# A change to a kernel

A Trainium2 kernel in raw Bass. Each change is traced through the code before it is run; then its result is given, and at the end why.

## The inputs

From the reference program:

~~~python
D_MODEL = 1024
BATCH = 1
SEQ = 512
DEPTH = 2
GRID_W = 64
CTX_LEN = 256
F32 = jnp.float32
EPS = 1e-6
NEG = -1e30
N_MOD = 9
FFN_RESIDUAL = 0.5
D_FF = 256 * math.ceil(8 * D_MODEL / 3 / 256)
HEAD_DIM = 64
A_Q_HEADS = D_MODEL // (2 * HEAD_DIM)
A_KV_HEADS = max(1, A_Q_HEADS // 4)
WINDOW = 128
BLOCK = 128
ROPE_BASE = 10000.0
R_DIM = 64
R_HEADS = D_MODEL // (2 * R_DIM)
R_CHUNK = 128
R_MIN_EXP = 5.0
A_Q_W = A_Q_HEADS * HEAD_DIM
A_KV_W = A_KV_HEADS * HEAD_DIM
R_W = R_HEADS * R_DIM
Q_WIDTHS = (A_Q_W, R_W, R_W)
KV_WIDTHS = (A_KV_W, A_KV_W, R_W, R_W)
Q_SIDE = sum(Q_WIDTHS)
IN_W = Q_SIDE + sum(KV_WIDTHS)
MIX_W = A_Q_W + R_W
HY_EMB = 33
HY_ORDER = 64
HY_SHORT = 3
HY_MAX_DECAY = math.log(1e-2) / 0.3
HY_MIN_DECAY = math.log(1e-2) / 1.5
N_EVEN = (DEPTH + 1) // 2
N_ODD = DEPTH // 2
kernel_name = 'hybrid_swa_retention_hyena_prefix_dit'
_drawn_inputs = setup_inputs
def setup_inputs(seed: int = 0) -> dict:
    key = jax.random.key(seed)
    ks = iter(jax.random.split(key, 32))
    D = D_MODEL
    def nrm(shape, s):
        return jax.random.normal(next(ks), shape, F32) * s
    expo = jnp.arange(R_HEADS, dtype=F32) + R_MIN_EXP
    decay0 = jnp.log(2.0 ** expo - 1.0)
    return {
        'x': nrm((BATCH, SEQ, D), 1.0),
        'c': nrm((BATCH, D), 1.0),
        'ctx': nrm((BATCH, CTX_LEN, D), 1.0),
        'c_ctx': nrm((D,), 1.0),
        'w_mod': nrm((DEPTH, D, N_MOD * D), 0.5 * D ** -0.5),
        'b_mod': nrm((DEPTH, N_MOD * D), 0.02),
        'norm_pre': 1.0 + nrm((DEPTH, 3, D), 0.02),
        'norm_post': 1.0 + nrm((DEPTH, 3, D), 0.02),
        'ffn_gate': nrm((DEPTH, 2, D, D_FF), D ** -0.5),
        'ffn_up': nrm((DEPTH, 2, D, D_FF), D ** -0.5),
        'ffn_down': nrm((DEPTH, 2, D_FF, D), D_FF ** -0.5),
        'mix_w_in': nrm((N_EVEN, D, IN_W), D ** -0.5),
        'attn_sink': nrm((N_EVEN, A_Q_HEADS), 0.5),
        'ret_decay': decay0 + nrm((N_EVEN, 2, R_HEADS), 0.1),
        'mix_w_out': nrm((N_EVEN, MIX_W, D), MIX_W ** -0.5),
        'hy_w_in': nrm((N_ODD, D, 3 * D), D ** -0.5),
        'hy_b_in': nrm((N_ODD, 3 * D), 0.02),
        'hy_short_w': nrm((N_ODD, HY_SHORT, 3 * D), HY_SHORT ** -0.5),
        'hy_short_b': nrm((N_ODD, 3 * D), 0.02),
        'hy_f0': nrm((N_ODD, HY_EMB, HY_ORDER), HY_EMB ** -0.5),
        'hy_fb0': nrm((N_ODD, HY_ORDER), 0.1),
        'hy_f1': nrm((N_ODD, HY_ORDER, HY_ORDER), HY_ORDER ** -0.5),
        'hy_fb1': nrm((N_ODD, HY_ORDER), 0.1),
        'hy_f2': nrm((N_ODD, HY_ORDER, HY_ORDER), HY_ORDER ** -0.5),
        'hy_fb2': nrm((N_ODD, HY_ORDER), 0.1),
        'hy_f3': nrm((N_ODD, HY_ORDER, 2 * D), 0.05 * HY_ORDER ** -0.5),
        'hy_freq': 1.0 + nrm((N_ODD, HY_ORDER), 0.02),
        'hy_bias': nrm((N_ODD, D), 1.0),
        'hy_w_out': nrm((N_ODD, D, D), D ** -0.5),
    }
def setup_inputs(seed=0):
    import zlib
    import numpy as np
    out = dict(_drawn_inputs(seed))
    spreads = {}
    factors = {'norm_pre': 3.172,
     'norm_post': 5.307,
     'attn_sink': 64.0,
     'hy_b_in': 6.024,
     'hy_short_b': 5.597,
     'hy_fb0': 4.56,
     'hy_fb1': 4.791,
     'hy_fb2': 2.941,
     'hy_freq': 8.0}
    for name, (base, spread) in spreads.items():
        noise = np.random.default_rng([zlib.crc32(name.encode()), seed]).standard_normal(out[name].shape)
        drawn = base * np.exp(spread * noise) if base else spread * noise
        out[name] = jnp.asarray(drawn.astype(out[name].dtype))
    for name, factor in factors.items():
        out[name] = (out[name] * factor).astype(out[name].dtype)
    return out
~~~

## The kernel

This version passes the check below. Parts that the changes do not touch are left out, as marked.

~~~python
from contextlib import ExitStack
import math
import numpy as np
import concourse.bass as bass
from concourse import mybir
F32 = mybir.dt.float32
F32R = mybir.dt.float32r
ALU = mybir.AluOpType
ACT = mybir.ActivationFunctionType
AX = mybir.AxisListType
P = 128
D = 1024
KT = D // P
# ... lines 14 to 20 left out
HEADS = 8
# ... lines 22 to 53 left out
SLOTS = make_slots()
LAST_SLOT = {t: s for s, (_, ts, _) in enumerate(SLOTS) for t in ts}
FIRST_SLOT = {t: s for s, (_, ts, _) in reversed(list(enumerate(SLOTS))) for t in ts}
SLOT_START = {s: t for t, s in FIRST_SLOT.items()}
PARTIAL = [s for s, (_, ts, _) in enumerate(SLOTS) if LAST_SLOT[ts[-1]] > s]
ROT_SLOTS = [s for s, (kind, _, _) in enumerate(SLOTS) if kind == "rot"]
VAL_SLOTS = [s for s, (kind, _, _) in enumerate(SLOTS) if kind in ("val", "val_ctx")]
COPY_SLOTS = [s for s, (kind, _, _) in enumerate(SLOTS) if kind != "rot"]
# ... lines 62 to 71 stand in the diff
def conv_bank(d):
    return BANKS + d if d < HALF else d - HALF
def out_bank(d, p):
    return BANKS + d if d < HALF else p % BANKS
def hy_block(n):
    return divmod(n, 2) if n < 16 else (n - 16, 2)
# ... lines 78 to 81 left out
def window(p):
    t, n = divmod(p, 4)
    lo, hi = max(n - 1, 0), min(n + 2, SEQ // P)
    return t, n, lo, hi, (hi - lo) * P + CTX
def stepped(eng, n, body, unrolled=False):
# ... lines 87 to 90 left out
    elif n > 2:
# ... lines 92 to 104 left out
        self.after = after
# ... lines 106 to 110 left out
def build(nc, io):
# ... lines 112 to 118 left out
    for which, half0, half1 in [(0, Mods(2, 0, 2, 6), Mods(8, 0, 1, 4, 1, {0: (8, 0)})), (0, None, None)]:
# ... lines 120 to 127 left out
    for which, half0, half1 in [(1, None, Mods(12, 1, 0, 4)), (2, Mods(16, 1, 4, 5, after=1), None)]:
# ... lines 129 to 145 left out
    with ExitStack() as ctx:
# ... lines 147 to 150 left out
        with ExitStack() as r:
# ... lines 152 to 158 left out
            bias_row = r.enter_context(nc.sbuf_tensor("bias_row", [P, D], F32))
# ... lines 160 to 184 left out
        prod = sb("prod", [P, 2, SEQ])
        square = sb("square", [P, 2, SEQ])
# ... lines 187 to 189 left out
        full = sb("full", [P, 2, SEQ])
        rinv_wide = full[:, 0, :].rearrange("p (t c) -> p t c", t=4)
        c_ctx_row = full[:].rearrange("p a c -> p (a c)")
# ... lines 193 to 210 left out
        with region():
# ... lines 212 to 217 left out
            silu = square
            mod_raw = rb("mod_raw", [P, RING, 1024])
            c_row = rb("c_row", [P, D])
# ... lines 221 to 255 left out
        with region():
# ... lines 257 to 260 left out
            f3 = rb("f3", [P, D])
            dft_f = rb("dft_f", [P, 2, 2, 2, P])
            taps = [taps0, taps1]
        with region():
            x0 = rb("x0", [P, KT, SEQ])
            u_t = rb("u_t", [P, KT, SEQ])
            u = rb("u", [P, 4, D])
            hy_cols = rb("hy_cols", [P, 5, 24])
            zp = rb("zp", [P, 2, SEQ + 2])
            dft = rb("dft", [P, 2, 4, P])
            idft = rb("idft", [P, 4, HB])
            spectrum0 = rb("spectrum0", [P, 2, 4, 512])
            with region():
                short = rb("short", [P, 2, SEQ])
# ... lines 275 to 285 stand in the diff
        def sums_in(bank, tiles, col=0):
            return psum[:, bank, col * SUM_W:(col + tiles) * SUM_W].rearrange("p (t w) -> p t w", w=SUM_W)[:, :, 0]
        CTX_STAT, CTX_RBC = 6, 7
        ctx_wide = mod_row[:].rearrange("p (t c) -> p t c", t=2)
        raw_landed = [sem(f"raw_landed{i}") for i in range(RING)]
        hi_split, lo_split, block_done, result_read = map(sem, ("hi_split", "lo_split", "block_done", "result_read"))
# ... lines 292 to 309 left out
        wide2 = full[:, 1, :].rearrange("p (t c) -> p t c", t=4)
# ... lines 311 to 343 left out
        weighed = [square[:, 0, :], square[:, 1, :], sumsq[:, :], aq[:, 3, :]]
# ... lines 345 to 355 left out
        uf_sum, uf_ready, product_step, yf_ready = map(sem, ("uf_sum", "uf_ready", "product_step", "yf_ready"))
# ... lines 357 to 361 left out
        def _(sp):
# ... lines 363 to 381 left out
            def store_filter(some):
                for n in some:
                    c, d = divmod(n, 3)
# ... lines 385 to 425 left out
        def _(pe):
# ... lines 427 to 454 left out
            def make_taps(pairs):
                pe.wait_ge(f3_landed, 16)
                pe.wait_ge(hid_ready, 3)
                for q in pairs:
                    c, t = divmod(q, 4)
# ... lines 460 to 528 left out
            def down(s, T, tiles, beside=lambda i: None, bank_of_sums=None):
# ... lines 530 to 532 left out
                def step(i, last):
                    for dd in range(2):
# ... lines 535 to 537 left out
                        for half in range(2):
# ... lines 539 to 542 left out
                            if bank_of_sums and half and d:
# ... lines 544 to 546 left out
                                stat(square[:, 1 - dd, :], T, d == 1, False, bank_of_sums).then_inc(square_used, 1)
# ... lines 548 to 569 left out
            def early_sums(s, part):
                sum2, sum3, _, _ = gain_buffers(s)
                if part == 0:
                    pe.wait_ge(square_used, KT * at["norm"] + KT - 1)
                    stat(sumsq, SEQ, True, False, STAT)
                elif part == 1:
# ... lines 576 to 579 left out
            def fused_norm(s):
# ... lines 581 to 585 left out
                stat(square[:, 1, :], SEQ, False, True, STAT).then_inc(square_used, 1)
# ... lines 587 to 598 left out
            def norm_sums(T, own, bank=STAT):
# ... lines 600 to 606 left out
                for d in range(added, KT):
                    pe.wait_ge(square_ready, KT * n + d + 1)
                    stat(square[:, d % 2, :], T, d == 0, d == KT - 1, bank).then_inc(square_used, 1)
# ... lines 610 to 689 left out
            def mixer_first():
                at["h"] += 2 * KT
                for n, tile in enumerate(FIRST):
# ... lines 693 to 704 left out
                    if n == 0:
                        pe.wait_ge(square_ready, KT * at["norm"] + KT)
                        stat(square[:, 1, :], CTX, False, True, CTX_STAT).then_inc(square_used, 1)
# ... lines 708 to 750 left out
            def mixer_second():
# ... lines 752 to 773 left out
                def post(s):
                    kind = SLOTS[s][0]
# ... lines 776 to 783 left out
                for s in range(len(SLOTS)):
# ... lines 785 to 793 left out
                    if s == 0:
                        pe.wait_ge(v_copied, 1)
                        value_turn(lambda t: sumsq[:, t * P:t * P + P], 6, 4)
                        value_turn(lambda t: prod[:, 1, t * P:t * P + P], 7, 2).then_inc(v_turned, 1)
# ... lines 798 to 943 left out
            def hyena():
# ... lines 945 to 969 left out
                def forward(c, j):
                    if (c, j) == (0, 0):
                        pe.wait_ge(waves_loaded, 16 * 2)
                    pe.wait_ge(u_ready, HALF * (c + 1))
                    for m in range(4):
                        n = 8 * c + 4 * j + m
                        if n >= 2:
                            pe.wait_ge(uf_ready, n - 1)
# ... lines 978 to 981 left out
                def back(c, i):
                    if i == 0:
                        if c == 0:
                            pe.wait_ge(uf_ready, 16)
# ... lines 986 to 988 left out
                    for part in range(2):
                        pe.wait_ge(yf_ready, 4 * c + 2 * i + part + 1)
# ... lines 991 to 1030 left out
        def _(act):
# ... lines 1032 to 1115 left out
            def square_x(src, T, base, tiles=range(KT)):
                n0 = KT * at["norm"]
                for d in tiles:
                    if base is not None:
                        act.wait_ge(x_ready, base + d + 1)
                    if n0 + d >= 2:
                        act.wait_ge(square_used, n0 + d - 1)
                    act.activation(square[:, d % 2, 0:T], src[:, d, 0:T], ACT.Square).then_inc(square_ready, 1)
            def norm(T, added=False, bank=STAT):
# ... lines 1125 to 1130 left out
                act.activation(rms[:, 0:T // P], sums_in(bank, T // P), ACT.Sqrt, bias=eps[:, 0:1],
                               scale=1.0 / D).then_inc(rms_ready, 1)
# ... lines 1133 to 1138 left out
            def adaln_tile(T, layer, i, who, hi, d):
# ... lines 1140 to 1142 left out
                act.activation(hi[:, d, 0:T], prod[:, d % 2, 0:T], ACT.Identity, bias=bias, scale=scale).then_inc(h_hi_ready, 1)
                if d >= 2:
                    act.wait_ge(h_ready, c0 + d - 1)
                act.activation(full[:, d % 2, 0:T], prod[:, d % 2, 0:T], ACT.Identity, bias=bias, scale=scale).then_inc(full_ready, 1)
# ... lines 1147 to 1230 left out
            def z_copy(r, bank):
                if r >= 2:
                    act.wait_ge(roped, r - 1)
                act.activation(full[:, r % 2, :], psum[:, bank, :], ACT.Copy).then_inc(z_copied, 1)
            def mixer_first():
# ... lines 1236 to 1249 left out
                def beside(n):
                    if n == 0:
                        norm(CTX, False, CTX_STAT)
                    elif n in (1, 2, 3):
                        square_ctx((range(2), range(2, 5), range(5, KT))[n - 1])
                    elif n == 4:
                        norm(CTX, True, CTX_STAT)
                    elif n in (6, 7):
# ... lines 1258 to 1296 left out
            def weigh_keys(t):
                if t == 0:
                    act.wait_ge(v_ready, ALL_VAL)
                elif t == 1:
# ... lines 1301 to 1317 left out
            def mixer_second():
                def value_out(s):
                    act.wait_ge(v_turned, val_index(s) + 1)
                    kind, tiles, _ = SLOTS[s]
                    c = (tiles[0] - RV[0]) * P
                    if kind == "val":
# ... lines 1324 to 1361 left out
            def retention():
                last = PAIRS_QK - 1
                def squares(t):
# ... lines 1365 to 1367 left out
                    act.activation(prod[:, 0, :], psum[:, BANK_OUT, :], ACT.Copy)
                    act.activation(full[:, 0, :], psum[:, BANK_OUT, :], ACT.Square).then_inc(osq_ready, 1)
                def rows_out(t):
# ... lines 1371 to 1373 left out
                    elif t >= 2:
# ... lines 1375 to 1382 left out
                def ret_out(t):
                    act.wait_ge(oval_ready, t + 1)
                    act.activation(h_hi[:, 4 + t, :], full[:, 0, :], ACT.Copy).then_inc(ret_hi_ready, 1)
# ... lines 1386 to 1421 left out
            def project(s, gain):
                n0, p0 = KT * at["norm"], at["p"]
                warm_root()
                for d in range(KT):
# ... lines 1426 to 1431 left out
                    act.activation(square[:, d % 2, :], y[:, d, :], ACT.Square).then_inc(square_ready, 1)
# ... lines 1433 to 1441 left out
            def hyena():
                adaln_in(SEQ, 1, 1, 0, h_hi)
                act.wait_ge(side_loaded, 16 * 5)
                act.wait_ge(padded, 1)
                def turned(d):
                    act.wait_ge(u_turned, d + 1)
                    act.activation(u[:, :, d * P:d * P + P], psum[:, 6 + d % 2, :].rearrange("p (t c) -> p t c", t=4),
# ... lines 1449 to 1454 stand in the diff
                        act.wait_ge(uf_sum, n + 1)
                        act.activation(u_f[c][:, j, m, :], psum[:, 4 + n % 2, :], ACT.Copy).then_inc(uf_ready, 1)
                for n in range(24):
                    b = hy_in.first + n
                    if n < 2:
                        split_hi(b + 4, 0, 1024)
                    elif n >= 4:
                        split_ahead(b)
                    d, kind = hy_block(n)
                    col = (8, 16, 0)[kind] + d
                    act.wait_ge(block_done, RING + b + 1)
                    if n >= 2:
                        act.wait_ge(conv_done, n - 1)
                    act.activation(zp[:, n % 2, 1:SEQ + 1], psum[:, at["p"] % 4, :], ACT.Identity,
                                   bias=hy_cols[:, 0, col:col + 1]).then_inc(z_ready, 1)
                    at["p"] += 1
# ... lines 1471 to 1476 stand in the diff
                    if n in TURN_AT:
                        turned(TURN_AT.index(n))
                    if n in FORWARD_AT:
                        spectrum(*FORWARD_AT[n])
                act.wait_ge(block_done, RING + hy_in.first + 24)
                for d in range(KT):
                    act.wait_ge(g_ready, d + 1)
                    act.activation(h_hi[:, d, :], x0[:, d, :], ACT.Copy).then_inc(g_hi_ready, 1)
# ... lines 1485 to 1489 left out
        def _(dve):
# ... lines 1491 to 1497 left out
            def split_lo(b0, i, cols):
                slot = b0 % RING
                dve.wait_ge(hi_split, b0 + 4 * i + 1)
                ins = dve.tensor_tensor(w_lo[:, slot, 0:cols], raw[:, slot, 0:cols], w_hi[:, slot, 0:cols].bitcast(F32),
                                        ALU.subtract)
# ... lines 1503 to 1511 left out
            def mod_finish(g, layer, v):
                dve.wait_ge(mod_turned, g + 1)
                turned = psum[:, MODT, 0:256].rearrange("p (h j c) -> p c j h", h=2, j=4)
                for who in range(2):
                    dst = mod[:, layer, bass.ds(v, 1), who, :].rearrange("p o (j h) -> p (o j) h", h=2)
                    bias = b_mod[:, layer, bass.ds(v, 1), :].rearrange("p o (j h) -> p (o j) h", h=2)
                    ins = dve.tensor_tensor(dst, turned[:, who], bias, ALU.add)
# ... lines 1519 to 1530 left out
            def mod_keep(mods, i):
                v, who = mods.at(i)
                dve.wait_ge(mod_used, KT * (mods.first + i) + RING + KT)
                dve.tensor_tensor(mod[:, mods.layer, bass.ds(v, 1), who, :], mod_cols[:].rearrange("p (o k) -> p o k", o=1),
                                  b_mod[:, mods.layer, bass.ds(v, 1), :], ALU.add).then_inc(mod_ready, 1)
            def keep_before(s, i):
# ... lines 1537 to 1540 left out
                elif pending:
# ... lines 1542 to 1549 left out
            def make_taps(some):
                for n in some:
                    q, half = divmod(n, 2)
                    c, t = divmod(q, 4)
# ... lines 1554 to 1557 left out
            def add_bias(c):
# ... lines 1559 to 1561 left out
                dve.tensor_tensor(taps[c][0:1, POS_TILES // 2, :], taps[c][0:1, POS_TILES // 2, :],
                                  bias_row[0:1, c * 512:c * 512 + 512], ALU.add).then_inc(bias_in, 1)
            def make_part(n):
# ... lines 1565 to 1570 left out
                dve.tensor_tensor(made[:, d, 2 * ri, :], even, odd, ALU.add)
                if ri == 0:
                    ins = dve.tensor_tensor(made[:, d, 1, :], even, odd, ALU.subtract)
                else:
                    ins = dve.scalar_tensor_tensor(made[:, d, 3, :], even, -1.0, odd, ALU.mult, ALU.add)
                ins.then_inc(filt_ready, 1)
            def gain_pre(layer, i):
                dve.wait_ge(mod_ready, MODS_FOR[layer, i, SCALE])
                for who in range(2 if (layer, i) < (0, 2) else 1):
                    ins = dve.scalar_tensor_tensor(gain_in[:, layer, i, who, :], mod[:, layer, 3 * i + SCALE, who, :], 1.0,
                                                   g_pre[:, layer, i, :], ALU.add, ALU.mult)
# ... lines 1582 to 1588 left out
            def hidden(layer):
# ... lines 1590 to 1597 left out
                seq(dve.tensor_scalar(a[:, :], psum[:, 0, :], fb[:, layer:layer + 1], fb[:, 3:4],
                                      ALU.add, ALU.mult))
                seq(dve.tensor_scalar(k, a[:, :], 1.0 / two_pi, magic, ALU.mult, ALU.add))
                seq(dve.tensor_scalar(k, k, magic, None, ALU.subtract))
                for c in (c1, c2, c3):
                    seq(dve.scalar_tensor_tensor(a[:, :], k, -c, a[:, :], ALU.mult, ALU.add))
                dve.tensor_scalar(a[:, :], a[:, :], -edge, edge, ALU.max, ALU.min).then_inc(hid_arg, 1)
            def gate_up(s, T, beside=lambda i, j: None):
                nonlocal pending
                b0, p0, f0 = s.first, at["p"], at["f"]
                def step(i, last):
                    for j in range(2):
                        if s.quad and isinstance(i, int) and i == 0:
                            ahead(s, i, 4 + j, last)
                        elif not (s is ffns[0][0] and isinstance(i, int) and (i, j) == (0, 0)):
# ... lines 1613 to 1617 left out
                        ins = dve.tensor_tensor(prod[:, j, 0:T], psum[:, bank, 0:T], silu[:, j, 0:T], ALU.mult)
# ... lines 1619 to 1622 left out
                        dve.tensor_tensor(act_lo[:, fl, 0:T], prod[:, j:j + 1, 0:T], act_hi[:, fl, 0:T].bitcast(F32),
                                          ALU.subtract).then_inc(act_ready, 1)
# ... lines 1625 to 1630 left out
            def add_square(n, T, d):
                dve.wait_ge(square_ready, n + 1)
                dve.wait_ge(square_used, n)
                if d == 0:
                    dve.tensor_copy(sumsq[:, 0:T], square[:, 0, 0:T]).then_inc(square_used, 1)
                    return
                dve.tensor_tensor(sumsq[:, 0:T], sumsq[:, 0:T], square[:, d % 2, 0:T], ALU.add).then_inc(square_used, 1)
            def gained(s, d, gain):
# ... lines 1639 to 1642 left out
                if 0 < d < KT - 1:
# ... lines 1644 to 1646 left out
                    dve.tensor_tensor(sum3, sum3, slots[d % 2], ALU.add).then_inc(gain_sums, 1)
                    dve.wait_ge(gain_sums, g0 + 3 * d - 1)
                    dve.tensor_tensor(sum2, sum2, cross, ALU.add).then_inc(gain_sums, 1)
            def fused_norm(s, gain, layer, i):
                n, f, s0, xr, c0 = at["norm"], at["fused"], at["step"], at["xr"], KT * at["pre"]
                t0, t1, t2 = small[:, 3, :], small[:, 4, :], small[:, 5, :]
# ... lines 1653 to 1655 left out
                seq(dve.tensor_tensor(t0, sums_in(GAIN_STAT, 4, 4), rinv[:, :], ALU.mult))
                seq(dve.scalar_tensor_tensor(t1, sums_in(GAIN_STAT, 4), 2.0, t0, ALU.mult, ALU.add))
                seq(dve.scalar_tensor_tensor(t2, t1, 1.0 / D, rinv[:, :], ALU.mult, ALU.mult))
                dve.tensor_tensor(kept_ms, kept_ms, t2, ALU.add).then_inc(ms_ready, 1)
                s0 = at["step"]
                def scaled(d):
                    dve.tensor_tensor(square[:, d % 2, :], y[:, d, :], psum[:, RBC, :], ALU.mult).then_inc(dve_step, 1)
# ... lines 1663 to 1668 left out
                for d in range(KT):
                    dve.wait_ge(dve_step, s0 + d + 1)
                    dve.scalar_tensor_tensor(x[:, d, :], square[:, d % 2, :], gain[:, d:d + 1], x[:, d, :],
                                             ALU.mult, ALU.add).then_inc(x_ready, 1)
# ... lines 1673 to 1679 left out
                    dve.tensor_tensor(prod[:, d % 2, :], x[:, d, :], psum[:, RBC2, :], ALU.mult).then_inc(norm_ready, 1)
# ... lines 1681 to 1687 left out
            def low(e, c0):
                dve.wait_ge(h_hi_ready, c0 + e + 1)
                dve.wait_ge(full_ready, c0 + e + 1)
                dve.tensor_tensor(h_lo[:, e, :], full[:, e % 2, :], h_hi[:, e, :].bitcast(F32), ALU.subtract).then_inc(h_ready, 1)
# ... lines 1692 to 1694 left out
            def down(s, T, final, beside=lambda i, j: None, gain=None, middle=lambda: None, far=False):
# ... lines 1696 to 1701 left out
                def step(i, last):
                    for dd in range(2):
# ... lines 1704 to 1714 left out
                        else:
                            ins = dve.tensor_tensor(dst, src, dst, ALU.add)
# ... lines 1717 to 1720 left out
                            if not far and not (last and dd):
                                dve.wait_ge(square_ready, n + 1)
                                dve.wait_ge(square_used, n)
                                dve.tensor_tensor(sumsq[:, 0:T], sumsq[:, 0:T], square[:, dd, 0:T],
                                                  ALU.add).then_inc(square_used, 1)
# ... lines 1726 to 1755 left out
            def adaln_tile(src, T, hi, lo, rinv_all, d):
                c0 = KT * at["pre"]
                if d < KT:
                    out, in0 = prod[:, d % 2, 0:T], src[:, d, 0:T]
# ... lines 1760 to 1762 left out
                if d >= 1:
# ... lines 1764 to 1766 left out
                    dve.tensor_tensor(lo[:, e, 0:T], full[:, e % 2, 0:T], hi[:, e, 0:T].bitcast(F32),
                                      ALU.subtract).then_inc(h_ready, 1)
            def adaln_out(dst, T, layer, i, who):
                s0, xr = at["step"], at["xr"]
                hold = [full[:, 0, 0:T], full[:, 1, 0:T], prod[:, 0, 0:T]]
                for d in range(KT + 1):
# ... lines 1773 to 1776 left out
                    if d:
                        e = d - 1
                        dve.wait_ge(dve_step, s0 + e + 1)
                        dve.scalar_tensor_tensor(dst[:, e, 0:T], hold[e % 3],
                                                 gain_out[:, layer, i, who, e:e + 1], dst[:, e, 0:T],
                                                 ALU.mult, ALU.add).then_inc(x_ready, 1)
# ... lines 1783 to 1811 left out
            def add_kept(n, d, T, src):
# ... lines 1813 to 1816 left out
                else:
                    dve.tensor_tensor(sumsq[:, 0:T], sumsq[:, 0:T], src, ALU.add).then_inc(square_used, 1)
            def post_tile(dst, T, who, d, bank):
                seq(dve.tensor_tensor(y[:, d, 0:T], y[:, d, 0:T], psum[:, bank, 0:T], ALU.mult))
                dve.scalar_tensor_tensor(dst[:, d, 0:T], y[:, d, 0:T], gain_out[:, 0, 0, who, d:d + 1], dst[:, d, 0:T],
                                         ALU.mult, ALU.add).then_inc(x_ready, 1)
# ... lines 1823 to 1921 left out
            def log_sigmoid():
# ... lines 1923 to 1931 left out
                for k in range(8, 0, -1):
                    seq(dve.scalar_tensor_tensor(ls[:, 2, :], ls[:, 2, :], 1.0 / (2 * k + 1), ls[:, 5, :], ALU.add, ALU.mult))
                seq(dve.scalar_tensor_tensor(ls[:, 3, :], ls[:, 2, :], 1.0, ls[:, 4, :], ALU.add, ALU.mult))
                seq(dve.tensor_scalar(ls[:, 0, :], ret[:, :], 0.0, None, ALU.min))
                seq(dve.scalar_tensor_tensor(log_decay[:, :], ls[:, 3, :], -2.0, ls[:, 0, :], ALU.mult, ALU.add))
                seq(dve.tensor_scalar(log_decay[:, HEADS:n], log_decay[:, HEADS:n], -1.0, None, ALU.mult))
                seq(dve.tensor_scalar(neg_sink, sink[:, :], -1.0, None, ALU.mult))
            def rotate(tile, r):
# ... lines 1940 to 1944 left out
                dve.tensor_tensor(prod[:, r % 2, :], full[:, r % 2, :], rope[:, 0, :], ALU.mult).then_inc(dve_step, 1)
                at["step"] += 1
                dve.wait_ge(swap_landed[r % 2], 64 * (r // 2 + 1))
                seq(dve.tensor_tensor(square[:, r % 2, :], square[:, r % 2, :], rope[:, 1, :], ALU.mult))
                if tile in AK:
                    for g in range(2):
                        for half in range(2):
                            src, dst = slice(HEAD * g, HEAD * g + HEAD), slice(HEAD * half, HEAD * half + HEAD)
                            ins = dve.tensor_tensor(ak[dst, g, 0:SEQ], prod[src, r % 2, :], square[src, r % 2, :], ALU.add)
                else:
                    dst = aq[:, tile, :] if tile in AQ else rk[:, tile - RK[0], 0:SEQ] if tile in RK else rq[:, tile - RQ[0], :]
                    ins = dve.tensor_tensor(dst, prod[:, r % 2, :], square[:, r % 2, :], ALU.add)
                ins.then_inc(roped, 1)
            def mixer_first():
# ... lines 1959 to 1971 left out
                def ctx_in_lo(tiles):
                    for d in tiles:
                        dve.wait_ge(h_hi_ready, c0 + d + 1)
                        dve.tensor_tensor(hc_lo[:, d, :], y[:, d, CTX:SEQ], hc_hi[:, d, :].bitcast(F32),
                                          ALU.subtract).then_inc(h_ready, 1)
                def beside(n):
                    if n == 0:
                        norm_root(CTX, ctx_wide)
                    elif n in (1, 2, 3):
                        dve.wait_ge(rbc_ready, at["norm"])
                        ctx_out((range(2), range(2, 5), range(5, KT))[n - 1])
                    elif n == 4:
                        norm_root(CTX, ctx_wide)
                    elif n == 6:
                        dve.wait_ge(rbc_ready, at["norm"])
                        ctx_in(range(KT))
                    elif n == 7:
                        ctx_in_lo(range(KT))
                for n, tile in enumerate(FIRST):
# ... lines 1991 to 1995 left out
                    if tile in AV:
# ... lines 1997 to 1999 left out
                        dve.tensor_copy(prod[:, 1, 0:CTX], psum[:, (bank + 1) % 4, 0:CTX]).then_inc(result_read, 1)
# ... lines 2001 to 2003 left out
                    elif tile in RG:
# ... lines 2005 to 2007 left out
                    elif tile in AK:
# ... lines 2009 to 2028 left out
            def take(p):
# ... lines 2030 to 2036 left out
                dve.scalar_tensor_tensor(probs[:, i, :, 0:own], psum[:, BANK_OWN:BANK_OWN + 2, 0:own], QK_SCALE,
                                         mask[:, m:m + own].unsqueeze(1).to_broadcast([P, 2, own]), ALU.mult,
                                         ALU.add).then_inc(banks_read, 1)
# ... lines 2040 to 2043 left out
                dve.tensor_tensor(stats[:, i, 4:6], stats[:, i, 2:4], sink[:, 2 * t:2 * t + 2], ALU.add).then_inc(scores_read, 1)
            def recip(p):
                i = 1 - p % 2
                dve.wait_ge(exp_ready, p + 1)
                seq(dve.tensor_tensor(stats[:, i, 0:2], stats[:, i, 4:6], stats[:, i, 6:8], ALU.add))
                dve.reciprocal(stats[:, i, 0:2], stats[:, i, 0:2]).then_inc(rsum_ready, 1)
            def zone_of():
# ... lines 2051 to 2053 left out
                held = vfb0[:].rearrange("p j a d c -> p (j a d c)")[:, 0:HEADS * P].rearrange("p (h n) -> p h n", h=HEADS)
                dve.tensor_tensor(zone[:], ramp, wide(log_decay[:, 0:HEADS]), ALU.mult).then_inc(dve_step, 1)
                at["step"] += 1
                seq(dve.tensor_tensor(held, ramp, wide(log_decay[:, HEADS:2 * HEADS]), ALU.mult))
                dve.tensor_tensor(zone[:], zone[:], held, ALU.min).then_inc(zone_args, 1)
            def zone_add():
                dve.wait_ge(zone_exp, 1)
                dve.tensor_tensor(zone[:], zone[:], ident[:].unsqueeze(1).to_broadcast([P, HEADS, P]), ALU.add).then_inc(zone_ready, 1)
# ... lines 2062 to 2067 left out
            def part_copy(s):
                kind, tiles, _ = SLOTS[s]
                wait_slot(dve, s)
                src = psum[:, s % 2, :]
                if kind == "keys":
                    t = tiles[0] - RK[0]
                    dst, src = rk[:, t:t + 2, SEQ:ALL], src.rearrange("p (t c) -> p t c", t=2)
                elif kind == "gate":
# ... lines 2076 to 2103 left out
            def retention():
                last = PAIRS_QK - 1
                def weigh_queries(t):
# ... lines 2107 to 2109 left out
                    elif t >= 2:
# ... lines 2111 to 2126 left out
                def chain(t):
# ... lines 2128 to 2133 left out
                    done = 8 * t
# ... lines 2135 to 2140 left out
                    for d in range(2):
                        c = 0 if d == 0 else CHUNKS - 1
                        dve.wait_ge(dve_step, at["step"] - 1 + d)
                        dve.tensor_tensor(states[:, d, c, :], states[:, d, c, :], term_of(orders[d][1], d),
                                          ALU.add).then_inc(states_ready, 1)
                        done += 1
                    for n in range(1, CHUNKS):
                        for d in range(2):
                            c, old = (n, n - 1) if d == 0 else (CHUNKS - 1 - n, CHUNKS - n)
                            dve.wait_ge(states_ready, done - 1)
                            dve.scalar_tensor_tensor(states[:, d, c, :], states[:, d, old, :], pair_decay[:, 1, d, t:t + 1],
                                                     term_of(orders[d][n + 1], d), ALU.mult, ALU.add).then_inc(states_ready, 1)
                            done += 1
                def att_out(t):
                    dve.wait_ge(att_hi_ready, t + 1)
                    src = aq[:, t, :] if t < 3 else psum[:, BANK_PV, :]
                    dve.tensor_tensor(h_lo[:, t, :], src, h_hi[:, t, :].bitcast(F32), ALU.subtract).then_inc(att_out_ready, 1)
                def invert(t):
                    dve.wait_ge(orms_ready, t + 1)
                    seq(dve.reciprocal(ls[:, t, HEADS:2 * HEADS], ls[:, t, 0:HEADS]))
                    dve.tensor_copy(full[:, 1, :].rearrange("p (n a c) -> p n a c", n=4, a=2),
                                    ls[:, t, HEADS:2 * HEADS].rearrange("p (n a) -> p n a", a=2).unsqueeze(3).to_broadcast([P, 4, 2, HEAD])
                                    ).then_inc(oinv_ready, 1)
                def finish(t):
# ... lines 2165 to 2167 left out
                    seq(dve.tensor_tensor(prod[:, 0, :], prod[:, 0, :], psum[:, BANK_NORM, :], ALU.mult))
                    dve.tensor_tensor(full[:, 0, :], prod[:, 0, :], silu_g[:, t, :], ALU.mult).then_inc(oval_ready, 1)
                def ret_out(t):
                    dve.wait_ge(ret_hi_ready, t + 1)
                    dve.tensor_tensor(h_lo[:, 4 + t, :], full[:, 0, :], h_hi[:, 4 + t, :].bitcast(F32),
                                      ALU.subtract).then_inc(ret_out_ready, 1)
# ... lines 2174 to 2205 left out
            def project(s, gain):
                n0, b0 = KT * at["norm"], s.first
                seq(dve.memset(sumsq[:, :], 0.0))
                for d in range(KT):
# ... lines 2210 to 2217 left out
                    if d < KT - 1:
                        dve.wait_ge(square_ready, n0 + d + 1)
                        dve.wait_ge(square_used, n0 + d)
                        dve.tensor_tensor(sumsq[:, :], sumsq[:, :], square[:, d % 2, :], ALU.add).then_inc(square_used, 1)
# ... lines 2222 to 2227 left out
            mixer_first()
            mixer_second()
            retention()
            dve.wait_ge(ms_kept, 1)
            mixer_out(mix_out, 0)
# ... lines 2233 to 2263 stand in the diff
                    dve.tensor_tensor(x0[:, d, :], psum[:, conv_bank(d), :], x0[:, d, :], ALU.mult).then_inc(g_ready, 1)
                def split_g(d):
                    dve.wait_ge(g_hi_ready, d + 1)
                    dve.tensor_tensor(h_lo[:, d, :], x0[:, d, :], h_hi[:, d, :].bitcast(F32), ALU.subtract).then_inc(g_split, 1)
# ... lines 2268 to 2273 stand in the diff
                        split_ahead(b)
                    d, kind = hy_block(n)
                    col = (8, 16, 0)[kind] + d
                    dst = x0[:, d, :] if kind == 2 else short[:, kind, :]
                    dve.wait_ge(mid_ready, n + 1)
                    dve.scalar_tensor_tensor(dst, zp[:, n % 2, 0:SEQ], hy_cols[:, 1, col:col + 1], dst, ALU.mult, ALU.add).then_inc(result_read, 1)
                    at["p"] += 1
                    dve.wait_ge(result_read, BANKS + at["p"])
                    dve.scalar_tensor_tensor(dst, zp[:, n % 2, 2:SEQ + 2], hy_cols[:, 3, col:col + 1], dst, ALU.mult, ALU.add).then_inc(conv_done, 1)
# ... lines 2283 to 2295 stand in the diff
                for d in range(HALF, KT):
                    split_g(d)
            hyena()
            mixer_out(hy_out, 1)
            ffn(ffns[4], SEQ, 1, 2, 0, x)
        @block.gpsimd
        def _(pool):
# ... lines 2303 to 2310 left out
            def swap(r0, r1):
                for r in range(r0, r1):
# ... lines 2313 to 2315 left out
                    for part in range(4):
                        dst, src = slice(32 * part, 32 * part + 32), slice(32 * (part ^ 1), 32 * (part ^ 1) + 32)
                        pool.dma_start(square[dst, r % 2, :], full[src, r % 2, :]).then_inc(swap_landed[r % 2], 16)
# ... lines 2319 to 2343 left out
            pool.wait_ge(x_ready, 40)
            pool.dma_start(hy_cols[:, 0, :], io["hy_b_in"]).then_inc(side_loaded, 16)
            pool.dma_start(hy_cols[:, 1:4, :], io["hy_short_w"]).then_inc(side_loaded, 16)
            pool.dma_start(hy_cols[:, 4, :], io["hy_short_b"]).then_inc(side_loaded, 16)
            pool.memset(zp[:], 0.0).then_inc(padded, 1)
            pool.dma_start(dft[:], io["dft"]).then_inc(waves_loaded, 16)
# ... lines 2350 to 2360 stand in the diff
    t = {}
    t["ident"] = np.eye(P, dtype=np.float32)
    half = HEAD // 2
    grid_w = 64
    pos = np.arange(SEQ)
    row, col = (pos // grid_w).astype(np.float32), (pos % grid_w).astype(np.float32)
# ... lines 2367 to 2399 left out
    deltas = np.abs(np.linspace(lo, hi, D, dtype=np.float32))
# ... lines 2401 to 2407 left out
    t["dft"] = np.ascontiguousarray(fwd.reshape(2, P, 4, P).transpose(1, 0, 2, 3)).astype(np.float32)
# ... lines 2409 to 2420 left out
def layout(inp):
# ... lines 2422 to 2426 left out
    o["w_mod"] = a["w_mod"][0, :, 0:2 * D].reshape(KT, P, 2, D).transpose(2, 0, 1, 3)
    o["w_rows"] = a["w_mod"].reshape(2, D, NMOD, KT, P).transpose(0, 2, 3, 4, 1)
    o["c_rows"] = np.broadcast_to(np.stack([a["c"][0], a["c_ctx"]])[:, None], (2, P, D))
    o["b_mod"] = columns(a["b_mod"].reshape(2, NMOD, D))
# ... lines 2431 to 2433 left out
    for l in range(2):
        for j in range(2):
            pair = np.stack([tiles(a["ffn_gate"][l, j]), tiles(a["ffn_up"][l, j])], 1)
            gu.append(pair.reshape(2 * FT, P, D))
            down = a["ffn_down"][l, j].reshape(FT, P, KT, P).transpose(2, 1, 0, 3)
            n = HALF_TILES[0]
            for out, part, per in ((da, down[:, :, :n], n // 2), (db, down[:, :, n:], (FT - n) // 2)):
                out.append(part.reshape(KT, P, 2, per, P).transpose(0, 2, 1, 3, 4).reshape(2 * KT, P, per * P))
# ... lines 2442 to 2444 left out
    o["hy_in"] = tiles(a["hy_w_in"][0])[[t * KT + d for d, t in ((d, (1, 2, 0)[kind]) for d, kind in map(hy_block, range(24)))]]
# ... lines 2446 to 2451 left out
    o["hy_bias"] = a["hy_bias"][0].reshape(1, D)
# ... lines 2453 to 2457 left out
    o["hy_f3"] = np.concatenate([a["hy_f3"][0][:, D:], a["hy_f3"][0][:, :D]], 0)
# ... lines 2459 to 2461 left out
def kernel(**inputs):
# ... lines 2463 to 2466 left out
    io = {k: nc.dram_tensor(f"in_{k}", v.shape, mybir.dt.from_np(v.dtype), kind="ExternalInput").ap()
          for k, v in arrays.items()}
    io["out"] = nc.dram_tensor("out", (P, KT, SEQ), F32, kind="ExternalOutput").ap()
# ... lines 2470 to 2472 left out
    return np.ascontiguousarray(got.transpose(2, 1, 0).reshape(1, SEQ, D))
~~~

## The check

Each version is built for the chip and then run in the instruction-level simulator with its race detector on. The run must end, and the outputs must be finite and agree with the reference within bounds. A version can fail by a data race, a semaphore race, a deadlock, NaN or inf, wrong values, a read of memory that it has not written, or a refusal by the build. The simulator fills memory that was never written with NaN and refuses most reads of bytes that still belong to an earlier tile. The race detector takes semaphore waits and drains, with what follows from them, as order. Queue order serves between TensorE's matmuls and transposes, except in the row-tile case below; on another engine it does not order a compute instruction's write after an earlier compute instruction's read, whatever the distance. It also counts as data races, when nothing orders them, two engines on one PSUM bank and 32-partition quadrant, reads included; two matmuls from different row tiles of one tiling mode into one bank and quadrant; and two Pool instructions in which different Q7 cores both read or both write the same 16 partitions, the cores being counted from each operand's start partition. A wait on an engine's compute instruction covers its earlier compute instructions. Most reads of SBUF or PSUM bytes last written under another tensor's name are refused, padding included.

## Change 1, to the kernel above

~~~diff
--- before.py
+++ after.py
@@ -62,10 +62,13 @@
 ALL_ROT, ALL_VAL = len(ROTATED) + len(ROT_SLOTS), 1 + len(VAL_SLOTS)
 HC_DONE = len(PARTIAL)
 TURN_AT = [5, 6, 7, 8, 10, 12, 14, 16]
-FORWARD_AT = {9: (0, 0), 10: (0, 1), 18: (1, 0), 19: (1, 1)}
+FORWARD_AT = {9: (0, 0), 10: (0, 1), 17: (1, 0), 18: (1, 1)}
 BACK_AT = {20: 0, 21: 1}
-STEPS = 7
-PRODUCTS_BY = [0] * 10 + [2, 5, 9, 12, 16, 19, 23, 26, 28, 30, 34, 38, 42, 46]
+STEPS = 28
+OLD_STEPS = 12
+SUMS_READY = (15, 19, 23, 27)
+COUNTED = STEPS - len(SUMS_READY)
+PRODUCTS_BY = [0] * 10 + [4, 12, 15, 18, 20, 22, 25, 28, 31, 39, 42, 50, 53, 56]
 GATES_AT = {22: (0, 1), 23: (2, 3)}
 HALF = KT // 2
 HY_TILES = 7 * KT
@@ -275,11 +278,12 @@
             with region():
                 spectrum1 = rb("spectrum1", [P, 2, 4, 512])
             u_f = [spectrum0, spectrum1]
-            y_f = [[u[:, 0:2, 0:512], u[:, 2:4, 0:512], u_t[:, 0:2, :], u_t[:, 2:4, :]],
-                   [u[:, 0:2, 512:D], u[:, 2:4, 512:D], u_t[:, 4:6, :], u_t[:, 6:8, :]]]
-            held = [[x0[:, 4:6, :], x0[:, 6:8, :]], [prod[:], dft[:].rearrange("p a b c -> p (a b c)").rearrange("p (m c) -> p m c", m=2)]]
-            filters = [[(spectrum1[:, 0, 2:4, :], prod[:]), (spectrum1[:, 1, 0:2, :], spectrum1[:, 1, 2:4, :]), (full[:], square[:])],
-                       [(spectrum0[:, 1, 0:2, :], spectrum0[:, 1, 2:4, :]), (spectrum0[:, 0, 0:2, :], spectrum0[:, 0, 2:4, :]), (full[:], square[:])]]
+            y_f = [[u[:, 0:2, 0:512], u_t[:, 0:2, :], u_t[:, 2:4, :], u[:, 2:4, 0:512]],
+                   [u[:, 0:2, 512:D], u_t[:, 4:6, :], u_t[:, 6:8, :], u[:, 2:4, 512:D]]]
+            unused_x0 = [x0[:, 4:6, :], x0[:, 6:8, :]]
+            used_up = [dft[:].rearrange("p a b c -> p (a b c)").rearrange("p (m c) -> p m c", m=2), full[:]]
+            filters = [[(prod[:], square[:]), (spectrum1[:, 1, 0:2, :], spectrum1[:, 1, 2:4, :]), (spectrum1[:, 0, 2:4, :], full[:])],
+                       [(spectrum0[:, 1, 0:2, :], spectrum0[:, 1, 2:4, :]), (spectrum0[:, 0, 0:2, :], spectrum0[:, 0, 2:4, :]), (full[:], prod[:])]]
         psum = ctx.enter_context(nc.psum_tensor("psum", [P, 8, 512], F32))
         DOWN_BANK, STAT, RBC, MODP, MODT = (4, 3), 4, 5, 6, 7
         SUM_W = 64
@@ -1449,6 +1453,8 @@
                                    ACT.Copy).then_inc(u_ready, 1)
                 def spectrum(c, j):
                     if (c, j) == (1, 0):
+                        act.wait_ge(product_step, OLD_STEPS)
+                    elif (c, j) == (1, 1):
                         act.wait_ge(yf_ready, 4)
                     for m in range(4):
                         n = 8 * c + 4 * j + m
@@ -1471,6 +1477,8 @@
                     act.wait_ge(z_ready, n + 1)
                     if kind == 0 and d:
                         act.wait_ge(u_t_ready, d)
+                    if kind == 2 and d == HALF:
+                        act.wait_ge(product_step, COUNTED + OLD_STEPS)
                     dst = x0[:, d, :] if kind == 2 else short[:, kind, :]
                     act.activation(dst, zp[:, n % 2, 1:SEQ + 1], ACT.Identity, bias=hy_cols[:, 4, col:col + 1],
                                    scale=hy_cols[:, 2, col:col + 1]).then_inc(mid_ready, 1)
@@ -2233,31 +2241,68 @@
             ffn(ffns[2], SEQ, 0, 2, 0, x, (1, 0))
             ffn(ffns[3], SEQ, 1, 0, 0, x, (1, 1))
             def hyena():
-                def product(k):
-                    unit, step = divmod(k, STEPS)
-                    c, i, part = unit // 4, unit % 4 // 2, unit % 2
-                    j = step // 2
-                    base = (STEPS - 1) * unit
-                    y_u = y_f[c][unit % 4]
-                    t0, t1 = held[c]
-                    t2 = y_f[c][3] if unit % 4 < 3 else filters[c][0][0]
-                    if step < 4:
-                        f, v = filters[c][i - j + 1][step % 2], u_f[c][:, j]
-                        w = v[:, 2:4, :] if (step % 2) != part else v[:, 0:2, :]
+                def product(n):
+                    c, k = divmod(n, STEPS)
+                    counted = lambda m: COUNTED * c + m - len([e for e in SUMS_READY if e < m])
+                    j = 0 if k < OLD_STEPS else 1
+                    i, step = divmod(k, 6) if j == 0 else divmod(k - OLD_STEPS, 8)
+                    y_re, y_im = y_f[c][2 * i:2 * i + 2]
+                    t0, t1 = unused_x0 if c == 0 or j == 0 else used_up
+                    f_re, f_im = filters[c][i - j + 1]
+                    u_re, u_im = u_f[c][:, j, 0:2, :], u_f[c][:, j, 2:4, :]
+                    if step == 0:
                         dve.wait_ge(uf_ready, 8 * c + 4 * j + 4)
                         dve.wait_ge(filt_loaded[c][i - j + 1], 16 * 2)
-                        if step == 1 and unit:
-                            dve.wait_ge(yf_ready, unit)
-                        dve.tensor_tensor((y_u, t0, t1, t2)[step], f, w, ALU.mult).then_inc(product_step, 1)
-                    elif step == 4:
-                        dve.wait_ge(product_step, base + 2)
-                        dve.tensor_tensor(y_u, y_u, t0, ALU.add if part else ALU.subtract).then_inc(product_step, 1)
-                    elif step == 5:
-                        dve.wait_ge(product_step, base + 4)
-                        dve.tensor_tensor(t1, t1, t2, ALU.add if part else ALU.subtract).then_inc(product_step, 1)
+                    if j == 0:
+                        if step == 0:
+                            dve.tensor_tensor(y_re, f_re, u_re, ALU.mult).then_inc(product_step, 1)
+                        elif step == 1:
+                            if i:
+                                dve.wait_ge(product_step, counted(k - 2))
+                            elif c:
+                                dve.wait_ge(yf_ready, 4)
+                            dve.tensor_tensor(t0, f_im, u_im, ALU.mult).then_inc(product_step, 1)
+                        elif step == 2:
+                            dve.tensor_tensor(y_im, f_re, u_im, ALU.mult).then_inc(product_step, 1)
+                        elif step == 3:
+                            if i:
+                                dve.wait_ge(product_step, counted(k - 3))
+                                dve.wait_ge(uf_ready, 8 * c + 8)
+                            dve.tensor_tensor(t1, f_im, u_re, ALU.mult).then_inc(product_step, 1)
+                        elif step == 4:
+                            dve.wait_ge(product_step, counted(k - 2))
+                            dve.tensor_tensor(y_re, y_re, t0, ALU.subtract).then_inc(product_step, 1)
+                        else:
+                            dve.wait_ge(product_step, counted(k - 1))
+                            dve.tensor_tensor(y_im, y_im, t1, ALU.add).then_inc(product_step, 1)
                     else:
-                        dve.wait_ge(product_step, base + 6)
-                        dve.tensor_tensor(y_u, y_u, t1, ALU.add).then_inc(yf_ready, 1)
+                        if step == 0:
+                            if i == 0:
+                                dve.wait_ge(product_step, counted(OLD_STEPS))
+                            else:
+                                dve.wait_ge(product_step, counted(k - 1))
+                            dve.tensor_tensor(t0, f_re, u_re, ALU.mult).then_inc(product_step, 1)
+                        elif step == 1:
+                            if i:
+                                dve.wait_ge(yf_ready, 4 * c + 2 * i)
+                            dve.tensor_tensor(t1, f_im, u_im, ALU.mult).then_inc(product_step, 1)
+                        elif step == 2:
+                            dve.wait_ge(product_step, counted(k - 1))
+                            dve.tensor_tensor(y_re, y_re, t0, ALU.add).then_inc(product_step, 1)
+                        elif step == 3:
+                            dve.wait_ge(product_step, counted(k))
+                            dve.tensor_tensor(y_re, y_re, t1, ALU.subtract).then_inc(yf_ready, 1)
+                        elif step == 4:
+                            dve.tensor_tensor(t0, f_re, u_im, ALU.mult).then_inc(product_step, 1)
+                        elif step == 5:
+                            dve.wait_ge(yf_ready, 4 * c + 2 * i + 1)
+                            dve.tensor_tensor(t1, f_im, u_re, ALU.mult).then_inc(product_step, 1)
+                        elif step == 6:
+                            dve.wait_ge(product_step, counted(k - 1))
+                            dve.tensor_tensor(y_im, y_im, t0, ALU.add).then_inc(product_step, 1)
+                        else:
+                            dve.wait_ge(product_step, counted(k))
+                            dve.tensor_tensor(y_im, y_im, t1, ALU.add).then_inc(yf_ready, 1)
                 def gate(d):
                     dve.wait_ge(back_ready, d + 1)
                     dve.wait_ge(conv_done, 16 + d + 1)
@@ -2268,6 +2313,9 @@
                 done = 0
                 for n in range(24):
                     b = hy_in.first + n
+                    for k in range(done, PRODUCTS_BY[n]):
+                        product(k)
+                    done = PRODUCTS_BY[n]
                     if n < 2:
                         split_lo(b + 4, 0, 1024)
                     elif n >= 4:
@@ -2283,13 +2331,8 @@
                     if kind == 1:
                         dve.wait_ge(conv_done, n + 1)
                         dve.tensor_tensor(u_t[:, d, :], short[:, 0, :], short[:, 1, :], ALU.mult).then_inc(u_t_ready, 1)
-                    for k in range(done, PRODUCTS_BY[n]):
-                        product(k)
-                    done = PRODUCTS_BY[n]
                     for g in GATES_AT.get(n, ()):
                         gate(g)
-                for k in range(done, 8 * STEPS):
-                    product(k)
                 for d in range(HALF):
                     split_g(d)
                     gate(HALF + d)
@@ -2350,11 +2393,15 @@
             pool.dma_start(idft[:], io["idft"]).then_inc(waves_loaded, 16)
             pool.wait_ge(h_ready, HY_TILES)
             for c in range(2):
-                if c:
-                    pool.wait_ge(yf_ready, 4)
-                for d in (1, 0, 2):
+                for d in (1, 2, 0):
                     pool.wait_ge(filt_stored[d], 32)
                     for part in range(2):
+                        if (c, d, part) == (1, 1, 0):
+                            pool.wait_ge(product_step, OLD_STEPS)
+                        elif (c, d, part) == (1, 2, 1):
+                            pool.wait_ge(yf_ready, 2)
+                        elif (c, d, part) == (1, 0, 0):
+                            pool.wait_ge(yf_ready, 4)
                         pool.dma_start(filters[c][d][part], filt_dram[c][:, d, 2 * part:2 * part + 2, :]).then_inc(filt_loaded[c][d], 16)
     return nc
 def constants():
~~~

### Trace

1. The hunks, in order.
   - Constants: `FORWARD_AT` moves forward(1, ·) to n = 17, 18. `STEPS` = 28, `OLD_STEPS` = 12, `SUMS_READY` and `COUNTED` = 24 are set, and `PRODUCTS_BY` is new.
   - Buffers: `y_f` is reordered, `held` becomes `unused_x0` and `used_up`, and `filters` is remapped over spectrum0, spectrum1, `prod`, `square` and `full`.
   - ACT `spectrum`: (1,0) waits on `product_step` 12 and (1,1) on `yf_ready` 4.
   - ACT at kind 2, d = 4: waits on `product_step` 36.
   - DVE `product` is rewritten. Products now run at the start of each trip, and the trailing product loop is removed.
   - Pool: filter order is (1, 2, 0), with three waits for c = 1.

2. Counts. The increments of `product_step` come from every k except 15, 19, 23 and 27, which increment `yf_ready`. `counted(m)` is the number of `product_step` increments among steps 0..m-1.
   - k = 14 waits counted(13) = 13, so k = 12 is done.
   - k = 15 waits counted(15) = 15.
   - k = 18 waits counted(17) = 16 and k = 19 waits 18.
   - k = 22 waits 19 and k = 23 waits 21.
   - k = 26 waits 22 and k = 27 waits 24.
   
   Each equals the increments up to the needed step, and for c = 1 the base is 24. All increments of both semaphores come from the DVE in order, so the values are exact.

3. Are the scratch tiles t0 and t1 rewritten before their readers finish?
   - k = 7 (t0) waits counted(5), which covers k = 4. k = 9 (t1) waits counted(6), which covers k = 5.
   - k = 12 waits counted(12).
   - k = 16 rewrites t0 read by k = 14, and the wait at k = 15 already covers that.
   - k = 17 waits `yf_ready` 4c+1, which is k = 15's increment. k = 20 waits counted(19), so k = 18 is done. k = 21 waits `yf_ready` 4c+2, which is k = 19's. k = 24 is covered by the wait at k = 23. k = 25 waits 4c+3.
   - For c = 1, k = 1 waits `yf_ready` 4, which covers both tiles.
   
   These close.

4. Filter buffers for c = 1.
   - d = 1 goes into spectrum0[:, 0] after `product_step` 12, when the j = 0 products of c = 0 have read it.
   - d = 2 part 0 goes into `full`, read as filters[0][2] only by k = 6..11, so the same wait serves.
   - d = 2 part 1 goes into `prod`, read as f_re at k = 12 and 16. `yf_ready` 2 comes from k = 19, which follows them in order.
   - d = 0 goes into spectrum0[:, 1] after `yf_ready` 4.
   
   ACT's writes into spectrum1[:, 0] follow `product_step` 12, and those into spectrum1[:, 1] follow `yf_ready` 4. `act.wait_ge(yf_ready, 4)` closes the last, since filters[0][1] serves i = j = 1 up to k = 27.

5. The x0 scratch against the convolution. At n = 20, d = 4, ACT waits for 36 = 24 + 12 before writing x0[:, 4]. That covers the last use of `unused_x0`, at c = 1, k = 11 (product 39). The DVE issues products 39..41 at the start of trip 20. Product 40 needs `uf_ready` 16, which ACT delivers in trip 18, and filters[1][0], which needs `yf_ready` 4. No cycle appears.

6. First writes into `y_f`, i = 0. For c = 0, `y_re` = u[:, 0:2, 0:512] and `y_im` = u_t[:, 0:2]. k = 0 waits `uf_ready` 4, that is forward(0,0) finished. `dft` holds 2 time tiles by 4 outputs, and u holds four time tiles, so forward(c, j) takes the two tiles 2j and 2j+1 of u; its matmul lines 978 to 981 are left out, but these shapes and the `u_f[c][:, j, m, :]` indexing say so. u[:, 0:2] is therefore free then. u_t[:, 0:4] was turned before `u_ready` 4, on which forward(0,0) waited. These are safe.

7. First writes, i = 1: `y_re, y_im = y_f[c][2 * i:2 * i + 2]` gives `y_re` = u_t[:, 2:4, :] (k = 6) and `y_im` = u[:, 2:4, 0:512] (k = 8). The latter holds the input of forward(0,1). What holds k = 8 back? Its branch is only

   `elif step == 2:` / `dve.tensor_tensor(y_im, f_re, u_im, ALU.mult)`

   with no wait. The wait `dve.wait_ge(uf_ready, 8 * c + 8)` stands in `elif step == 3:`, which is k = 9, after the write was issued. Step 3 itself writes only t1 in x0.

8. Does an earlier DVE wait cover it? Products 4..11 run at the start of trip 11.
   - k = 6 waits `uf_ready` 4 and filters[0][2]. The Pool loads that filter behind `h_ready` and `filt_stored`, which do not follow forward(0,1) in any printed line.
   - k = 7 waits counted(5), the DVE's own steps.
   - Trip 10 waited `mid_ready` 11. ACT increments that before its `spectrum(0, 1)` in the same trip.
   
   Forward(0,1) must come after PE's block 10: its m = 2 (n = 6) waits `uf_ready` 5, which ACT supplies only after `block_done` of block 10. So nothing up to k = 8 implies that forward(0,1) has read u[:, 2:4]. `uf_ready` 4 lets its matmuls n = 4 and 5 still be in flight and n = 6 and 7 not yet issued.

9. Does the earlier form agree that this wait mattered? There, u[:, 2:4] was `y_f[c][1]`, first written by unit 1, after unit 0's step 2 had waited `uf_ready` 8c+8. The new order loses that cover.

10. The same at c = 1: product 36 (k = 8, trip 19) writes u[:, 2:4, 512:D], behind `uf_ready` 12 from product 28 and `mid_ready` 19. ACT's spectrum(1,1) runs after `mid_ready` 19 and needs forward(1,1). k = 9 again carries the 8c+8 wait one step late, so the gap repeats.

11. Remaining places.
    - `used_up[0]` is `dft`, written from c = 1, k = 12, after `uf_ready` 16, so forward has finished.
    - `used_up[1]` is `full`, written at k = 13, after counted(12) covers its last filter read.
    - All 56 products are issued by n = 23, so the removed trailing loop leaves none out.
    - `short` overlaps only spectrum1[:, 0, 0:2], which no filter uses. spectrum(1,0) needs `u_ready` 8, which follows the last use of `short`.

12. Weighing. The one fault found is the write of `y_im` at k = 8 into u[:, 2:4, 0:512] while TensorE may still read it for forward(0,1). It is a write after read across engines with no semaphore between them, so it is unordered on every schedule, and it is met first at c = 0. Wrong spectra could follow if the write wins, but the race detector would object to the accesses themselves. The remaining doubt is the unseen forward lines. A data race is forecast.

Verdict before the run: it fails with a data race (chance of passing: 7 in 100).

### Result

The version failed with a data race.

~~~text
RaceCondition: Single-core race (core 0)
WRITE(u) without proper synchronization with prior op READ(u) which is PE instruction #8557, but this WRITE is only synchronized with PE instructions through #8548.
Prior Instruction I-9937 :  PE Matmult wait:S[uf_ready]>=5 out=[dt.float32@psum_set+2048:[[4096, 128], [1, 512]]] in=[dt.float32@u_set+2048:[[4096, 128], [1, 512]], dt.float32@dft_set+256:[[1024, 128], [1, 128]]] start_tensor_calc=True stop_tensor_calc=False tile_size=(128, 128) tile_position=(0, 0) 
Current Instruction I-18329 : DVE TensorTensor out=[dt.float32@u_set+2048:[[4096, 128], [1024, 2], [1, 512]]] in=[dt.float32@spectrum1_set+1024:[[4096, 128], [1, 1024]], dt.float32@spectrum0_set+1024:[[4096, 128], [1, 1024]]] op=AluOpType.mult  update:S[product_step]++1
~~~

## Trying a fix

Step 7 found this fault. I-18329 is k = 8 at c = 0, writing from `u_set+2048`. PE #8557 (I-9937, `uf_ready`>=5) reads there for n = 6, while the DVE is synchronized only through #8548. The 8c+8 wait must precede k = 8; this also mends step 10's case.

~~~diff
--- before.py
+++ after.py
@@ -2264,9 +2264,10 @@
                             dve.tensor_tensor(t0, f_im, u_im, ALU.mult).then_inc(product_step, 1)
                         elif step == 2:
+                            if i:
+                                dve.wait_ge(uf_ready, 8 * c + 8)
                             dve.tensor_tensor(y_im, f_re, u_im, ALU.mult).then_inc(product_step, 1)
                         elif step == 3:
                             if i:
                                 dve.wait_ge(product_step, counted(k - 3))
-                                dve.wait_ge(uf_ready, 8 * c + 8)
                             dve.tensor_tensor(t1, f_im, u_re, ALU.mult).then_inc(product_step, 1)
                         elif step == 4:
~~~

`uf_ready` 8 or 16 follows every forward matmul of its c, so k = 8 and k = 36 write u only after those reads. The DVE already waited for the same count one product later in the same trip, with no increment of its own needed between, so no new deadlock should arise, and no count changes. The step 3 write goes to x0 and needs only its own wait. What remains is a second race in left-out PE or closing lines; a pass is more likely. Chance of passing: 88 in 100.

The patched version passed the check.

The run confirms that moving the 8c+8 wait before k = 8 removes the reported race and exposes no other; the patched version was not run on a chip. It cures the fault, and the same line serves c = 1. It makes k = 8 wait for ACT's last forward copies as well, although the race was only with the matmuls that read `u`; no part of the change is undone. That `uf_ready` 8 or 16 follows every forward matmul rests partly on the left-out lines 978 to 981, where `uf_sum` should be raised; the clean run agrees with it.

## Why change 1 failed

The rule comes from the check: a write on one engine after another engine's read needs semaphore order. Queue order does not make up for a wait that comes later, since a wait at k = 9 holds back k = 9 and what follows it, never k = 8. Before the change, unit 0's step 2 waited for the same count before unit 1 first wrote the slice.

The Trainium skill's architecture overview says that engines run in parallel, ordered only by semaphores, so a chip could overwrite `u` before it is read (not run).

The trace in hindsight. Steps 7 and 8 decided it, and both hold. Step 6 rested on left-out matmul lines for which tiles of `u` forward(0, 1) reads; the message bears its reading out. The repeat at c = 1 in step 10, where `uf_ready` 12 stood and 16 is needed, was not reached by the failing run. The patched version closes it by the same moved line, and its run shows no race there. Step 9's comparison with the earlier form holds too.

To carry over. When a change reorders which instruction first overwrites a buffer that another engine reads, check for each new first write that a wait from which the end of those reads follows stands before that instruction, and not only before the next one on the queue.
